# A change to a kernel

A Trainium2 kernel in raw Bass. Each change is traced through the code before it is run; then its result is given, and at the end why.

## The inputs

From the reference program:

~~~python
D_MODEL = 1024
BATCH = 1
SEQ = 1024
DEPTH = 1
DEC_BATCH = 8
DEC_SEQ = 8
PAST_LEN = 1024
PAGE_SIZE = 128
D_ATTN = D_MODEL // 2
D_SSM = D_MODEL - D_ATTN
H_A = 4
DV = D_ATTN // H_A
DQK = DV // 2
Q_BLOCK = 128
SSM_CH = 16
SSM_GROUPS = D_SSM // SSM_CH
SSM_P = 64
PEER_HEADS = 8
PEER_KEYS = 128
PEER_EXPERTS = PEER_KEYS * PEER_KEYS
PEER_TOPK = 16
PEER_DKEY = 256
PEER_DHALF = PEER_DKEY // 2
PEER_BLOCK = 128
ALPHA = (2.0 * DEPTH) ** 0.25
BETA = (8.0 * DEPTH) ** -0.25
EPS = 1e-5
MASK_VALUE = -1e30
kernel_name = "hymba_diffattn_s5_peer_step"
~~~

The reference program's inputs, by name, type and shape:

~~~text
x_prompt: float32 [1, 1024, 1024]
x_sample: float32 [8, 8, 1024]
cache_k: float32 [1, 80, 128, 4, 2, 64]
cache_v: float32 [1, 80, 128, 4, 128]
state_ssm_re: float32 [1, 8, 32, 64]
state_ssm_im: float32 [1, 8, 32, 64]
page_table: int32 [8, 8]
w_in: float32 [1, 1024, 2048]
lambda_q1: float32 [1, 64]
lambda_k1: float32 [1, 64]
lambda_q2: float32 [1, 64]
lambda_k2: float32 [1, 64]
attn_subln_g: float32 [1, 128]
ssm_lambda_re: float32 [1, 32, 64]
ssm_lambda_im: float32 [1, 32, 64]
ssm_log_dt: float32 [1, 32]
ssm_b_re: float32 [1, 32, 64, 16]
ssm_b_im: float32 [1, 32, 64, 16]
ssm_c_re: float32 [1, 32, 16, 64]
ssm_c_im: float32 [1, 32, 16, 64]
ssm_d: float32 [1, 32, 16]
ssm_w_glu: float32 [1, 512, 512]
ssm_b_glu: float32 [1, 512]
w_out: float32 [1, 1024, 1024]
ln1_g: float32 [1, 1024]
ln1_b: float32 [1, 1024]
peer_w_q: float32 [1, 1024, 2048]
peer_q_g: float32 [1, 256]
peer_sub_keys: float32 [1, 8, 2, 128, 128]
peer_u: float32 [1, 16384, 1024]
peer_v: float32 [1, 16384, 1024]
ln2_g: float32 [1, 1024]
ln2_b: float32 [1, 1024]
~~~

## The kernel

This version passes the check below. Parts that the changes do not touch are left out, as marked.

~~~python
import math
from contextlib import ExitStack
import numpy as np
import concourse.bass as bass
from concourse import mybir
from concourse.alu_op_type import AluOpType as ALU
F32 = mybir.dt.float32
I32 = mybir.dt.int32
U32 = mybir.dt.uint32
ACT = mybir.ActivationFunctionType
X = mybir.AxisListType.X
P = 128
DM = 1024
KC = DM // P
SEQ = 1024
NT = SEQ // P
DB, DS = 8, 8
SR = DB * DS
TR = SEQ + SR
DA = 512
H = 4
DQ = 64
DV = 128
G, C, SP_ = 32, 16, 64
GP = G // 2
L = 8
NCH = SEQ // L
NC = NCH + DB
PAST = 1024
PG = 8
EH = 8
TOP = 16
NK = EH * TOP
NKEY = 128
EPS = 1e-5
ALPHA = 2.0 ** 0.25
LAM_INIT = 0.8 - 0.6 * math.exp(0.0)
SLOPE = [2.0 ** (-8.0 * (h + 1) / H) for h in range(H)]
QSCALE = [DQ ** -0.5 / s for s in SLOPE]
MASKED = -1e34
LOW = -3.0e38
WB = SEQ - P
RING = 6
# ... lines 44 to 46 left out
MAGIC = 12582912.0
class Steps:
    def __init__(self, eng, sem):
        self.eng, self.sem, self.n = eng, sem, 0
    def __call__(self, ins):
        self.n += 1
        ins.then_inc(self.sem, 1)
        self.eng.wait_ge(self.sem, self.n)
    def restart(self):
        self.eng.sem_clear(self.sem)
        self.n = 0
def build(nc, a, o):
    top = ExitStack()
    with top:
        def alloc(ctx):
            def sb(name, shape, dt=F32):
                return ctx.enter_context(nc.sbuf_tensor(name, shape, dt))
            return sb
        sems = {}
        def sem(name):
            if name not in sems:
                sems[name] = top.enter_context(nc.semaphore(name))
            return sems[name]
        sb = alloc(top)
        ident = sb("ident", [P, P])
        kT = sb("kT", [P, H, TR])
        vrows = sb("vrows", [P, NT + 1, DA])
        neglam = sb("neglam", [P, 1])
        psum = top.enter_context(nc.psum_tensor("psum", [P, 8, 512], F32))
        bank = [psum[:, i, :] for i in range(8)]
        scr_q = nc.dram_tensor("scr_q", (P, H, TR), F32, kind="Internal").ap()
        scr_s = nc.dram_tensor("scr_s", (P, H, TR), F32, kind="Internal").ap()
        scr_u = nc.dram_tensor("scr_u", (G, C, L, NC), F32, kind="Internal").ap()
        scr_y = nc.dram_tensor("scr_y", (G, C, L, NC), F32, kind="Internal").ap()
        startup(nc, a, o, alloc, sem, ident, kT, vrows, neglam, bank, scr_q, scr_u, scr_y, scr_s)
        trunk(nc, a, o, alloc, sem, ident, kT, vrows, neglam, bank, psum, scr_q, scr_s)
def startup(nc, a, o, alloc, sem, ident, kT, vrows, neglam, bank, scr_q, scr_u, scr_y, scr_s):
    with ExitStack() as ctx:
        sb = alloc(ctx)
# ... lines 86 to 100 left out
        BB = sb("BB", [P, 2, GP, C])
        bigA = sb("bigA", [P, G * P])
        bigB = sb("bigB", [P, 2 * GP * NC])
        CP = sb("CP", [P, 2, GP, L + 1, C])
        EX = sb("EX", [P, 2, GP, NCH])
# ... lines 106 to 108 left out
        BP = bigA[:, :].rearrange("p (n i j c) -> p n i j c", n=2, i=GP, j=L)
        T = bigA[:, :].rearrange("p (g c) -> p g c", g=G)
        W = bigB[:, 0:2 * GP * P].rearrange("p (i n c) -> p i n c", i=GP, n=2)
        HP = bigB[:, :].rearrange("p (n i c) -> p n i c", n=2, i=GP)
        K0 = tAB[0:C, :, :].rearrange("c a b -> c (a b)").rearrange("c (g m d) -> c g m d", g=G, m=L)
        V = kT[:, :, :].rearrange("p h t -> p (h t)").rearrange("p (n i c) -> p n i c", n=2, i=GP)
        U = vrows[:, :, :].rearrange("p t n -> p (t n)")[:, 0:G * NC].rearrange("p (g n) -> p g n", g=G)
# ... lines 116 to 125 left out
        CHUNK = [(0, 384), (384, 384), (768, TR - 768)]
        BLOCKS = [6, 7, 0, 1, 2, 3, 4, 5]
        U0, Q0, K_0, G0, V_0 = 0, 12, 24, 42, 62
        def rows_of(t):
            return P if t < NT else SR
        def glu_block(b):
            return (32 * b, 32) if b < 4 else (NCH, DB)
        def w_slot(i):
            return w[:, i % 3, :, :], f"w_in{i % 3}", 16 * (i // 3 + 1)
        with nc.Block() as block:
            @block.sync
            def _(sp):
                def w_load(i):
                    if i >= 3:
                        sp.wait_ge(sem("w_done"), i - 2)
                    sp.dma_start(w[:, i % 3, :, :], a["w_in"][BLOCKS[i]]).then_inc(sem(f"w_in{i % 3}"), 16)
                def x_load(c):
                    t0, n = CHUNK[c]
                    sp.dma_start(xT[:, :, t0:t0 + n], a["x_T"][:, :, t0:t0 + n]).then_inc(sem(f"xT_in{c}"), 16)
                def k_out(n):
                    blk, t = divmod(n, NT + 1)
                    rows = rows_of(t)
                    dst = k_rows[t * P:t * P + P, :] if t < NT else ks_rows
                    sp.wait_ge(sem("k_row"), n + 1)
                    sp.dma_start(dst[:, 256 * blk:256 * blk + 256], krow[:rows, n % 3, :]).then_inc(sem(f"k_out{n % 3}"), 16)
                def v_out(n):
                    blk, t = divmod(n, NT + 1)
                    rows = rows_of(t)
                    dst = v_rows[t * P:t * P + P, :] if t < NT else vs_rows
                    sp.wait_ge(sem("v_row"), n + 1)
                    sp.dma_start(dst[:, 256 * blk:256 * blk + 256], vrows[:rows, t, 256 * blk:256 * blk + 256])\
                      .then_inc(sem("v_out"), 16)
# ... lines 158 to 225 left out
            @block.gpsimd
            def _(pool):
                pool.memset(ident[:, :], 0.0).then_inc(sem("id0"), 1)
                pool.wait_ge(sem("id0"), 1)
                pool.affine_select(out=ident[:, :], in_=ident[:, :], compare_op=ALU.not_equal, fill=1.0,
                                   base=0, pattern=[[-1, P]], channel_multiplier=1).then_inc(sem("ident"), 1)
                pool.wait_ge(sem("ss_Wps"), 8)
                pool.memset(T, 0.0).then_inc(sem("T_zero"), 1)
            @block.tensor
            def _(pe):
                def ring(n):
                    if n >= 4:
                        pe.wait_ge(sem("z_ev"), n - 3)
                    return bank[n % 4]
                def columns(n, i, q, c):
                    slot, name, value = w_slot(i)
                    t0, cols = CHUNK[c]
                    pe.wait_ge(sem(name), value)
                    pe.wait_ge(sem(f"xT_in{c}"), 16)
                    out = ring(n)
                    for k in range(KC):
                        last = pe.matmul(out[:, 0:cols], slot[:, k, P * (q % 2):P * (q % 2) + P], xT[:, k, t0:t0 + cols],
                                         start=k == 0, stop=k == KC - 1)
                    last.then_inc(sem("z_ps"), 1)
                def rows(n, i, t):
                    slot, name, value = w_slot(i)
                    pe.wait_ge(sem(name), value)
                    r = rows_of(t)
                    out = ring(n)
                    for k in range(KC):
                        last = pe.matmul(out[:r, 0:256], xT[:, k, t * P:t * P + r], slot[:, k, :], start=k == 0, stop=k == KC - 1)
                    last.then_inc(sem("z_ps"), 1)
                def k_columns(n):
                    r = rows_of(n % (NT + 1))
                    pe.wait_ge(sem("k_row"), n + 1)
                    if n < 2:
                        pe.wait_ge(sem("ss_y"), GP // 3 + 1)
                    else:
                        pe.wait_ge(sem("k_Tcopied"), n - 1)
                    for c in range(2):
                        last = pe.transpose(bank[4 + n % 2][:, c * P:c * P + r], krow[:r, n % 3, c * P:(c + 1) * P], ident[:r, :r])
                    last.then_inc(sem("k_T"), 1)
                for n in range(12):
                    columns(U0 + n, n // 6, n // 3, n % 3)
                    if n % 6 == 5:
                        pe.sem_inc(sem("w_done"), 1)
                pe.wait_ge(sem("ident"), 1)
                pe.wait_ge(sem("ss_BP"), 1)
                for r in range(8):
# ... lines 275 to 353 left out
            def _(act):
# ... lines 355 to 359 left out
                act.wait_ge(sem("prm_in"), 32)
                act.activation(s1[:, 3, :], prm[:, 2 * GP:3 * GP], ACT.Exp).then_inc(sem("ss_dt"), 1)
                act.wait_ge(sem("lam_dots"), 1)
                act.activation(lams[:, 2:4], lams[:, 0:2], ACT.Exp).then_inc(sem("lam_exp"), 1)
                act.wait_ge(sem("ss_arg"), 1)
                act.activation(s1[:, 5, :], s1[:, 4, :], ACT.Exp).then_inc(sem("ss_mag"), 1)
                act.wait_ge(sem("ss_arg"), 2)
                act.activation(s1[:, 8, :], s1[:, 7, :], ACT.Sin)
# ... lines 368 to 389 left out
                for i in range(GP):
                    act.wait_ge(sem("ss_Vps"), i + 1)
                    act.activation(V[:, :, i, :], bank[4 + i % 2][:, 0:2 * NC].rearrange("p (n c) -> p n c", n=2),
                                   ACT.Copy).then_inc(sem("ss_Vcopied"), 1)
                for u in range(12, 24):
                    evict(Q0 + u - 12, u, QSCALE[(u - 12) // 3])
# ... lines 396 to 403 left out
                for n in range(2 * (NT + 1)):
                    r = rows_of(n % (NT + 1))
                    act.wait_ge(sem("z_ps"), K_0 + n + 1)
                    if n >= 3:
                        act.wait_ge(sem(f"k_out{n % 3}"), 16 * (n // 3))
                        act.wait_ge(sem("k_T"), n - 2)
                    act.activation(krow[:r, n % 3, :], bank[(K_0 + n) % 4][:r, 0:256], ACT.Copy).then_inc(sem("z_ev"), 1)
                    act.wait_ge(sem("z_ev"), K_0 + n + 1)
                    act.sem_inc(sem("k_row"), 1)
# ... lines 413 to 431 left out
            def _(dve):
                step = Steps(dve, sem("dve_step"))
                tt, ts = dve.tensor_tensor, dve.tensor_scalar
                def cmul(ore, oim, ar, ai, br, bi, shape, neg_im=False):
                    n = int(np.prod(shape))
                    names = " ".join("wxyz"[:len(shape)])
# ... lines 438 to 616 left out
def trunk(nc, a, o, alloc, sem, ident, kT, vrows, neglam, bank, psum, scr_q, scr_s):
    with ExitStack() as ctx:
        sb = alloc(ctx)
# ... lines 620 to 625 left out
        bias = sb("bias", [P, SEQ + DS])
        qT = sb("qT", [P, H, P])
        oT = qT
        sT = sb("sT_t", [P, 4, P])
        E = sb("E", [P, 2 * SEQ])
        aT = sb("aT", [P, KC, P])
        x1 = sb("x1", [P, 2, DM])
        junk = sb("junk", [P, DM], mybir.dt.bfloat16)
        UV = sb("UV", [P, RING, 2 * DM])
        D = sb("D", [P, RING, SR])
        id2 = sb("id2", [P, SR])
        small = sb("small", [P, 64])
# ... lines 638 to 647 left out
        it = sb("it", [P, 2 * EH, TOP], U32)
# ... lines 649 to 654 left out
        icur = sb("icur", [P, 2, NK], U32)
        iot_i = sc2[:, 0:TOP].bitcast(I32)
        iot = sb("iot", [P, TOP])
        acts = sb("acts", [P, RING])
        ge = sb("ge", [P, RING])
        wge = sb("wge", [P, RING])
        qbd = sb("qbd", [P, H, 64])
        vnew = sc[0:DS, :, :].rearrange("p a b -> p (a b)")
        PTn = sb("PTn", [DS, 64])
        sel = sb("sel", [64, P])
        rowc = sb("rowc", [64, 8])
        headm = sb("headm", [64, H])
        wm = sb("wm", [64, DS])
        rowi = sb("rowi", [64, 2], I32)
        pages = sb("pages", [1, DB * PG], I32)
        Kst = wq[:, :, :, :].rearrange("p s k n -> p s (k n)").rearrange("p s (g n) -> p s g n", n=DA)
        Ef = E[:, :]
        def S2(c, nk):
            return psum[:, 2 * c:2 * c + 2, :].rearrange("p b n -> p (b n)")[:, 0:nk]
        y_prompt = o[0].rearrange("b t d -> (b t) d")
        y_sample = o[1].rearrange("b t d -> (b t) d")
# ... lines 676 to 678 left out
        def wait(eng, name, value):
            if value > 0:
                eng.wait_ge(sem(name), value)
        def steps(t):
            return NK if t < NT else NK // 2
        def rows_of(t):
            return P if t < NT else SR
        def number(t, k):
            return NK * t + k
        def order(t):
            return range(EH) if t < NT else (0, 4, 1, 5, 2, 6, 3, 7)
        def groups(t):
            return ((0, 1), (1, 3), (3, 8)) if t < NT else ((0, 2), (2, 4), (4, 8))
        def group_of(t, k):
            p = k // TOP if t < NT else 2 * (k // TOP)
            return next(g for g, (p0, p1) in enumerate(groups(t)) if p < p1)
        def column(t, k):
            return k if t < NT else 2 * (k - k % TOP) + k % TOP
        def landed(n):
            return f"uv_in{n % RING}", 16 * (n // RING + 1)
        def sp_pages(sp, b, kind, half):
            for pg in range(4 * half, 4 * half + 4):
                page = sp.value_load(pages[0:1, PG * b + pg:PG * b + pg + 1], min_val=0, max_val=ku.shape[0] - 1)
                src, dst, name = (ku, Kst[:, pg // 4, pg % 4, :], f"s_K{half}") if kind == "k" else \
                    (vu, vrows[:, pg, :], "s_V")
                sp.dma_start(dst, src[bass.ds(page, 1), :, :].rearrange("g t n -> (g t) n")).then_inc(sem(name), 16)
        def sp_front(sp, t):
            wait(sp, "h_ready", 2 * t)
            rows = rows_of(t)
            sp.dma_start(qT[:, :, :rows], scr_q[:, :, t * P:t * P + rows]).then_inc(sem("q_in"), 16)
            sp.dma_start(sT[:, :, :rows], scr_s[:, :, t * P:t * P + rows]).then_inc(sem("sT_in"), 16)
            if t == NT:
# ... lines 711 to 714 left out
                for b in range(DB):
                    wait(sp, "s_O", b)
                    sp_pages(sp, b, "v", 0)
                    sp_pages(sp, b, "v", 1)
                    if b == 0:
                        wait(sp, "topk_done", EH * NT)
                    sp.dma_start(vnew, vrows[DS * b:DS * b + DS, NT, :]).then_inc(sem("vnew_in"), 16)
                    if b < DB - 1:
                        for half in range(2):
# ... lines 724 to 726 left out
            wait(sp, "y_out3", 16 * (t - 1))
            sp.dma_start(x1[:, t % 2, :], a["x_all"][t * P:(t + 1) * P, :]).then_inc(sem("xin"), 16)
            if t == 0:
                sp.dma_start(w_out[:, :, :], a["w_out"][0].rearrange("(k p) n -> p k n", p=P)).then_inc(sem("w_out_in"), 16)
# ... lines 731 to 737 left out
        def sp_spread(sp, g):
            if g == 0:
                wait(sp, "x1_ready", NT + 1)
                sp.dma_start(x1[SR:P, NT % 2, :], x1[0:SR, NT % 2, :]).then_inc(sem("spread"), 16)
            p0, p1 = groups(NT)[g]
            wait(sp, "cur_ready", 3 * NT + g + 1)
            for cur in (icur, gcur):
                pairs = cur[:, NT % 2, TOP * p0:TOP * p1].rearrange("p (q s k) -> p s q k", s=2, k=TOP)
                sp.dma_start(pairs[SR:P, 0, :, :], pairs[0:SR, 1, :, :]).then_inc(sem("spread"), 16)
        def pool_gather(pool, t, k):
            n = number(t, k)
            g = group_of(t, k)
            wait(pool, "cur_ready", 3 * t + g + 1)
            if t == NT:
                wait(pool, "spread", 16 + 32 * (g + 1))
            wait(pool, "vsum_done", n - RING + 1)
            pool.indirect_dma_start(out=UV[:, n % RING, :], out_offset=None, in_=table,
                                    in_offset=bass.IndirectOffsetOnAxis(ap=icur[:, t % 2, column(t, k):column(t, k) + 1], axis=0))\
                .then_inc(sem(f"uv_in{n % RING}"), 16)
        def pe_scores(pe, t, h):
            wait(pe, "q_in", 16 * t + 16)
            if h == 0:
                wait(pe, "sc_ready", EH * t)
            wait(pe, "aT_ready", 4 * t + h)
            nk = P * (t + 1)
            for c in range(2):
                for k0 in range(0, nk, 512):
                    n = min(512, nk - k0)
                    last = pe.matmul(bank[2 * c + k0 // 512][:, 0:n], qT[64 * c:64 * c + 64, h, :],
                                     kT[64 * c:64 * c + 64, h, k0:k0 + n], start=True, stop=True)
            last.then_inc(sem("scores"), 1)
        def pe_map_columns(pe, t, h):
            wait(pe, "map_ready", 4 * t + h + 1)
            nk = P * (t + 1)
            for j in range(t + 1):
                last = pe.transpose(bank[j // 4][:, j % 4 * P:(j % 4 + 1) * P], Ef[:, nk + j * P:nk + (j + 1) * P], ident[:, :])
            last.then_inc(sem("aT_ps"), 1)
        def pe_values(pe, t, h):
            wait(pe, "aT_ready", 4 * t + h + 1)
            for j in range(t + 1):
                last = pe.matmul(bank[4][:, h * DV:(h + 1) * DV], aT[:, j, :], vrows[:, j, h * DV:(h + 1) * DV],
                                 start=j == 0, stop=j == t)
            last.then_inc(sem("o_ready"), 1)
        def pe_sample_keys(pe, b, r):
            for pg in (2 * r, 2 * r + 1):
                if pg % 4 == 0:
                    wait(pe, f"s_K{pg // 4}", 64 * (b + 1))
                wait(pe, "s_KT", 8 * b + pg - 1)
                for h in range(H):
                    last = pe.transpose(bank[(3, 5)[pg % 2]][:, h * P:(h + 1) * P],
                                        Kst[:, pg // 4, pg % 4, h * P:(h + 1) * P], ident[:, :])
                last.then_inc(sem("s_KTps"), 1)
        def pe_sample_scores(pe, b, half):
            if half == 0:
                wait(pe, "q_in", 16 * NT + 16)
                wait(pe, "s_KT", 8 * b + 8)
                wait(pe, "s_qbd", b + 1)
                wait(pe, "s_Om", b)
            for e, (k0, n) in list(enumerate(((0, 512), (512, 512), (SEQ + DS * b, DS))))[half:2 * half + 1]:
                for h in range(H):
                    last = pe.matmul(bank[e][0:64, 0:n], qbd[:, h, :], kT[:, h, k0:k0 + n], start=h == 0, stop=h == H - 1)
            if half:
                last.then_inc(sem("s_scores"), 1)
        def pe_sample_map(pe, b):
            wait(pe, "s_exp", b + 1)
            for pg in range(PG):
                pe.transpose(bank[0][:, 64 * pg:64 * pg + 64], Ef[0:64, P * pg:P * pg + P], ident[0:64, 0:64])
            pe.transpose(bank[1][0:DS, 0:64], Ef[0:64, SEQ:SEQ + DS], ident[0:64, 0:64]).then_inc(sem("s_PTps"), 1)
        def pe_sample_values(pe, b):
            wait(pe, "s_PT", b + 1)
            wait(pe, "s_V", 128 * (b + 1))
            wait(pe, "vnew_in", 16 * (b + 1))
            for pg in range(PG):
                pe.matmul(bank[2][0:64, :], aT[:, pg, 0:64], vrows[:, pg, :], start=pg == 0, stop=False)
            pe.matmul(bank[2][0:64, :], PTn[:, :], vnew, start=False, stop=True).then_inc(sem("s_O"), 1)
        def pe_sample_sum(pe, b):
            wait(pe, "s_Om", b + 1)
            pe.matmul(bank[4][0:64, :], sel[:, 56 - DS * b:120 - DS * b], Ef[0:64, SEQ + 16:SEQ + 16 + DA],
                      start=b == 0, stop=b == DB - 1).then_inc(sem("s_acc"), 1)
        def pe_output(pe, t, r):
            rows = rows_of(t)
            if r == 3:
                wait(pe, "on_ready", t + 1)
                for h in range(H):
                    last = pe.transpose(bank[5][:, h * P:h * P + rows], Ef[:rows, h * P:(h + 1) * P], ident[:rows, :rows])
                last.then_inc(sem("oT_ps"), 1)
            if r in (5, 6):
                wait(pe, "oT_ready", t + 1)
                wait(pe, "sT_in", 16 * t + 16)
                wait(pe, "w_out_in", 16)
                e = r - 5
                for k in range(KC):
                    cols = (oT if k < 4 else sT)[:, k % 4, :rows]
                    last = pe.matmul(bank[e][:rows, :], cols, w_out[:, k, 512 * e:512 * e + 512],
                                     start=k == 0, stop=k == KC - 1)
                last.then_inc(sem("h_ready"), 1)
            if r == 13:
                wait(pe, "x1_ready", t + 1)
                for k in range(KC):
                    last = pe.transpose(bank[2 + k // 4][:, k % 4 * P:k % 4 * P + rows], x1[:rows, t % 2, k * P:(k + 1) * P],
                                        ident[:rows, :rows])
                last.then_inc(sem("x1T_ps"), 1)
# ... lines 840 to 916 left out
        def act_sample(act, b, r):
            if b < DB and r < 4:
                for pg in (2 * r, 2 * r + 1):
                    if pg == 0:
                        wait(act, "s_scores", b)
                    wait(act, "s_KTps", 8 * b + pg + 1)
                    act.activation(kT[:, :, pg * P:(pg + 1) * P], bank[(3, 5)[pg % 2]][:, :].rearrange("p (h t) -> p h t", h=H),
                                   ACT.Copy).then_inc(sem("s_KT"), 1)
            if 1 <= b <= DB and r == 0:
                wait(act, "s_max", b)
                act.activation(Ef[0:64, 0:SEQ + DS], Ef[0:64, 0:SEQ + DS], ACT.Exp, bias=small[0:64, 2:3],
                               accum_out=small[0:64, 4:5]).then_inc(sem("s_exp"), 1)
            if 1 <= b <= DB and r == 1:
                wait(act, "s_PTps", b)
                act.activation(aT[:, :, 0:64], bank[0][:, :].rearrange("p (g r) -> p g r", g=PG), ACT.Copy)
                act.activation(PTn[:, :], bank[1][0:DS, 0:64], ACT.Copy).then_inc(sem("s_PT"), 1)
        def act_output(act, t, r):
            rows = rows_of(t)
            if r == 1:
                wait(act, "ss_ready", t + 1)
                act.activation(small[:rows, 12:16], small[:rows, 8:12], ACT.Sqrt).then_inc(sem("sr_ready"), 1)
            if r == 10:
                wait(act, "var_ready", t + 1)
                act.activation(small[:rows, 17:18], small[:rows, 16:17], ACT.Sqrt).then_inc(sem("sd_ready"), 1)
            if r == 14:
                wait(act, "x1T_ps", t + 1)
                for e in range(2):
                    last = act.activation(aT[:, 4 * e:4 * e + 4, :rows],
                                          bank[2 + e][:, :].rearrange("p (k t) -> p k t", k=4)[:, :, :rows], ACT.Copy)
                last.then_inc(sem("x1T_ready"), 1)
        def act_head(act, t, e, r):
            n = EH * t + e
            rows = rows_of(t)
            if r == 1:
# ... lines 951 to 953 left out
                wait(act, "q_sq", n + 1)
                act.activation(qh[:rows, :], bank[4][:rows, 0:2 * NKEY], ACT.Copy).then_inc(sem("q_copied"), 1)
            if r == 3:
                wait(act, "qT_ps", n + 1)
                act.activation(qTh[:, :, :rows], bank[5][:, 0:2 * P].rearrange("p (c t) -> p c t", c=2)[:, :, :rows], ACT.Copy)\
                   .then_inc(sem("qT_ready"), 1)
            if r == 5:
                wait(act, "sc_ps", n + 1)
                wait(act, "topk_done", n - 1)
                act.activation(sc[:rows, e % 2, :], bank[0][:rows, 0:2 * NKEY], ACT.Copy).then_inc(sem("sc_ready"), 1)
        def act_combine(act, t, g, r):
            rows = rows_of(t)
            p0, p1 = groups(t)[g]
            if r == 1:
                wait(act, "qs_ready", 3 * t + g + 1)
                act.activation(small[:rows, 40 + p0:40 + p1], small[:rows, 32 + p0:32 + p1], ACT.Sqrt).then_inc(sem("qr_ready"), 1)
            if r == 3:
                wait(act, "lg_ready", 3 * t + g + 1)
                act.activation(gcur[:rows, t % 2, TOP * p0:TOP * p1].rearrange("p (e k) -> p e k", k=TOP), best[:rows, p0:p1, :],
                               ACT.Exp).then_inc(sem("ex_ready"), 1)
        def act_front(act, t, f):
            if t < NT:
                h, r = divmod(f, AT)
                if h < H:
                    act_attention(act, t, h, r)
            else:
                act_sample(act, *divmod(f, ST))
            act_output(act, t, f - base(t))
            for e, r in heads_at(t, f):
                act_head(act, t, e, r)
            for g in range(3):
                act_combine(act, t, g, f - combine_at(t, g))
        def act_expert(act, t, k):
            n = number(t, k)
            j = n % RING
            wait(act, "dot_done", n + 1)
            act.activation(ge[:, j:j + 1], acts[:, j:j + 1], ACT.Gelu).then_inc(sem("gelu_done"), 1)
            wait(act, "gelu_done", n + 1)
            act.activation(wge[:, j:j + 1], ge[:, j:j + 1], ACT.Copy, scale=gcur[:, t % 2, column(t, k):column(t, k) + 1])\
               .then_inc(sem("gated"), 1)
            wait(act, "gated", n + 1)
            act.activation(D[:, j, :], id2[:, :], ACT.Copy, scale=wge[:, j:j + 1])\
               .then_inc(sem("diag_done"), 1)
        def act_finish(act, t, part):
            if part == 0:
                wait(act, "var2_ready", t + 1)
                rows = rows_of(t)
                act.activation(small[:rows, 19:20], small[:rows, 18:19], ACT.Sqrt).then_inc(sem("sd2_ready"), 1)
            if part == 1:
                wait(act, "y_ready", t + 1)
                dst = y_prompt[t * P:(t + 1) * P, :] if t < NT else y_sample
                act.dma_start(dst, x1[:rows_of(t), t % 2, :]).then_inc(sem("y_out3"), 16)
        def dve_attention(dve, step, t, h, r):
            nk = P * (t + 1)
            if r in (2, 3):
# ... lines 1009 to 1014 left out
                if c:
                    dve.tensor_scalar(small[:, 2:4], small[:, 0:2], -1.0, None, ALU.mult).then_inc(sem("max_ready"), 1)
            if r == 6:
                wait(dve, "exp_ready", 4 * t + h + 1)
                step(dve.reciprocal(small[:, 6:8], small[:, 4:6]))
                step(dve.tensor_scalar(small[:, 7:8], small[:, 7:8], neglam[:, 0:1], None, ALU.mult))
                step(dve.tensor_scalar(Ef[:, 0:nk], Ef[:, 0:nk], small[:, 6:7], None, ALU.mult))
            if r == 7:
                dve.scalar_tensor_tensor(out=Ef[:, nk:2 * nk], in0=Ef[:, nk:2 * nk], scalar=small[:, 7:8], in1=Ef[:, 0:nk],
                                         op0=ALU.mult, op1=ALU.add).then_inc(sem("map_ready"), 1)
        def dve_sample_setup(dve, step):
            wait(dve, "aT_ps", 4 * NT)
            step(dve.tensor_scalar(bias[0:64, 0:WB], bias[0:64, 0:WB], rowc[:, 6:7], None, ALU.add))
            step(dve.tensor_scalar(bias[0:64, WB:SEQ], bias[0:64, WB - P:WB], float(P), None, ALU.add))
            step(dve.tensor_scalar(bias[0:64, SEQ:], iot[0:64, 0:DS], rowc[:, 0:1], None, ALU.subtract))
            step(dve.tensor_scalar(wm[:, 0:DS], bias[0:64, SEQ:], 0.0, MASKED, ALU.is_gt, ALU.mult))
            step(dve.tensor_tensor(bias[0:64, SEQ:], bias[0:64, SEQ:], wm[:, 0:DS], ALU.add))
        def dve_sample(dve, step, b, r):
            if b < DB and r == 0:
                wait(dve, "q_in", 16 * NT + 16)
                wait(dve, "s_scores", b)
                flat = qbd[:, :, :].rearrange("p h r -> p (h r)")
                for c in range(2):
                    for h in range(H):
                        last = dve.tensor_copy(flat[64 * c:64 * c + 64, 80 * h + DS * c:80 * h + DS * c + DS],
                                               qT[64 * c:64 * c + 64, h, DS * b:DS * b + DS])
                last.then_inc(sem("s_qbd"), 1)
            if b < DB and r == 5:
                wait(dve, "s_acc", b)
                wait(dve, "s_scores", b + 1)
                S = psum[0:64, 0:3, :].rearrange("p b n -> p (b n)")[:, 0:SEQ + DS]
                step(dve.tensor_tensor(Ef[0:64, 0:SEQ + DS], S, bias[0:64, :], ALU.add))
                step(dve.tensor_scalar(Ef[0:64, 0:SEQ + DS], Ef[0:64, 0:SEQ + DS], rowc[:, 1:2], None, ALU.mult))
                step(dve.reduce_max(small[0:64, 0:1], Ef[0:64, 0:SEQ + DS], X))
                dve.tensor_scalar(small[0:64, 2:3], small[0:64, 0:1], -1.0, None, ALU.mult).then_inc(sem("s_max"), 1)
            if 1 <= b <= DB and r == 1:
                wait(dve, "s_exp", b)
                step(dve.reciprocal(small[0:64, 6:7], small[0:64, 4:5]))
                step(dve.tensor_scalar(small[0:64, 6:7], small[0:64, 6:7], rowc[:, 2:3], None, ALU.mult))
                step(dve.tensor_scalar(wm[:, 0:H], headm[:, :], small[0:64, 6:7], None, ALU.mult))
            if 1 <= b <= DB and r == 3:
                wait(dve, "s_O", b)
                dve.tensor_tensor(Ef[0:64, SEQ + 16:SEQ + 16 + DA].rearrange("p (h v) -> p h v", h=H),
                                  bank[2][0:64, :].rearrange("p (h v) -> p h v", h=H),
                                  wm[:, 0:H].rearrange("p (h u) -> p h u", u=1).broadcast_to((64, H, DV)), ALU.mult)\
                   .then_inc(sem("s_Om"), 1)
        def layer_norm(dve, step, x, rows, gain, stats, agg, col, var_sem, sd_sem, n, part):
            if part == 0:
                for e in range(2):
                    ins = dve.bn_stats(stats[:rows, e, :], x[:rows, 512 * e:512 * e + 512])
                step(ins)
                step(dve.bn_aggr(agg[:rows, :], stats[:rows, :, :].rearrange("p a b -> p (a b)")))
                dve.tensor_scalar(small[:rows, col:col + 1], agg[:rows, 1:2], EPS, None, ALU.add).then_inc(sem(var_sem), 1)
            if part == 1:
                wait(dve, sd_sem, n)
                step(dve.reciprocal(small[:rows, col + 1:col + 2], small[:rows, col + 1:col + 2]))
                step(dve.tensor_scalar(x[:rows, :], x[:rows, :], agg[:rows, 0:1], small[:rows, col + 1:col + 2],
                                       ALU.subtract, ALU.mult))
                wait(dve, "ln_in", 64)
                step(dve.tensor_tensor(x[:rows, :], x[:rows, :], lng[:rows, gain, :], ALU.mult))
            if part == 2:
                return dve.tensor_tensor(x[:rows, :], x[:rows, :], lng[:rows, gain + 1, :], ALU.add)
# ... lines 1077 to 1112 left out
        def dve_topk(dve, step, src, scratch, vals, idxs):
            step(dve.max(vals[:, 0:8], src))
            step(dve.max_index(idxs[:, 0:8], vals[:, 0:8], src))
            step(dve.match_replace(scratch, vals[:, 0:8], src, LOW))
            step(dve.max(vals[:, 8:16], scratch))
            step(dve.max_index(idxs[:, 8:16], vals[:, 8:16], scratch))
# ... lines 1119 to 1142 left out
            def wide(v):
                return v.rearrange("p (e u) -> p e u", u=1).broadcast_to((rows, ng, TOP))
# ... lines 1145 to 1179 left out
        def dve_front(dve, step, t, f):
            if t < NT:
                h, r = divmod(f, AT)
                if h < H:
                    dve_attention(dve, step, t, h, r)
            else:
                if f == 0:
                    dve_sample_setup(dve, step)
                dve_sample(dve, step, *divmod(f, ST))
            dve_output(dve, step, t, f - base(t))
            for e, r in heads_at(t, f):
                dve_head(dve, step, t, e, r)
            for g in range(3):
                dve_combine(dve, step, t, g, f - combine_at(t, g))
        def dve_expert(dve, t, k):
            n = number(t, k)
            dve.wait_ge(sem(landed(n)[0]), landed(n)[1])
            wait(dve, "dot_done", n)
            dve.tensor_tensor_reduce(out=junk[:, :], in0=UV[:, n % RING, 0:DM], in1=x1[:, t % 2, :], scale=1.0,
                                     scalar=0.0, op0=ALU.mult, op1=ALU.add, accum_out=acts[:, n % RING:n % RING + 1])\
               .then_inc(sem("dot_done"), 1)
# ... lines 1201 to 1213 left out
        def dve_finish(dve, step, t, part):
            ins = layer_norm(dve, step, x1[:, t % 2, :], rows_of(t), 2, bn2, mv2, 18, "var2_ready", "sd2_ready", t + 1, part)
            if part == 2:
                ins.then_inc(sem("y_ready"), 1)
        AT = 12
        ST = 6
        def base(t):
            return 4 * AT if t < NT else ST * DB + 6
        def heads_from(t, e):
            return base(t) + 15 + (5 if t < NT else 4) * e
        def heads_at(t, f):
            return [(e, f - heads_from(t, e)) for e in range(EH) if 0 <= f - heads_from(t, e) < 10]
        def combine_at(t, g):
            return heads_from(t, groups(t)[g][1] - 1) + 10
        def lead(t):
            return combine_at(t, 0) + 5
        def fronts(t, k):
            own = [(t, lead(t) + k)]
            return own + [(t + 1, k - NK + lead(t + 1))] if t < NT and k >= NK - lead(t + 1) else own
        with nc.Block() as block:
            @block.sync
            def _(sp):
                sp.dma_start(pages[:, :], a["page_table"].rearrange("(o b) g -> o (b g)", o=1)).then_inc(sem("pages_in"), 16)
                sp.dma_start(keysT[:, :, :], a["peer_keys"]).then_inc(sem("keys_in"), 16)
                with nc.allow_non_contiguous_dma(reason="1 KB in all"):
                    sp.dma_start(gk[:, :], a["peer_q_g"][0].rearrange("(c d) -> d c", c=2)).then_inc(sem("keys_in"), 16)
                sp.dma_start(subg[:, :], a["attn_subln_g"][0, :].partition_broadcast(P)).then_inc(sem("keys_in"), 16)
                for t in range(NT + 1):
                    sp_front(sp, t)
                sp_spread(sp, 1)
                sp_spread(sp, 2)
                sp.wait_ge(sem("y_out3"), 16 * (NT + 1))
            @block.gpsimd
            def _(pool):
                pool.iota(Ef[:, 0:SEQ].bitcast(I32), [[1, SEQ]], base=P - SEQ, channel_multiplier=-1).then_inc(sem("iota"), 1)
                pool.iota(iot_i, [[1, TOP]], base=0, channel_multiplier=0).then_inc(sem("iota"), 1)
                pool.iota(rowi[:, :], [[0, 2]], base=0, channel_multiplier=1).then_inc(sem("iota"), 1)
                pool.memset(qbd[:, :, :], 0.0).then_inc(sem("iota"), 1)
                for t in range(NT + 1):
                    for k in range(steps(t)):
                        pool_gather(pool, t, k)
            @block.tensor
            def _(pe):
                for f in range(lead(0)):
                    pe_front(pe, 0, f)
                for t in range(NT + 1):
                    for k in range(steps(t)):
                        for u, f in fronts(t, k):
                            pe_front(pe, u, f)
                        pe_expert(pe, t, k)
            @block.scalar
            def _(act):
                for f in range(lead(0)):
                    act_front(act, 0, f)
                for t in range(NT + 1):
                    for k in range(steps(t)):
                        act_expert(act, t, k)
                        for u, f in fronts(t, k):
                            act_front(act, u, f)
                        if t and k in (4, 7):
                            act_finish(act, t - 1, (k - 4) // 3)
                act_finish(act, NT, 0)
                act_finish(act, NT, 1)
            @block.vector
            def _(dve):
# ... lines 1279 to 1287 left out
                for c in range(2):
                    ins = dve.tensor_scalar(keysT[:, :, :].rearrange("p (e c) n -> p c e n", c=2)[:, c, :, :],
                                            keysT[:, :, :].rearrange("p (e c) n -> p c e n", c=2)[:, c, :, :],
                                            gk[:, c:c + 1], None, ALU.mult)
                step(ins)
                dve.sem_inc(sem("keys_ready"), 1)
                q, slope, mw, hf, cf, rf = (rowc[:, n:n + 1] for n in range(6))
                step(dve.tensor_copy(rf, rowi[:, 0:1]))
                for dst, sh, mask in ((q, 0, DS - 1), (cf, 3, 1), (hf, 4, H - 1)):
                    step(dve.tensor_scalar(rowi[:, 1:2], rowi[:, 0:1], sh, mask, ALU.arith_shift_right, ALU.bitwise_and))
                    step(dve.tensor_copy(dst, rowi[:, 1:2]))
                step(dve.tensor_tensor(rowc[:, 6:7], rf, q, ALU.subtract))
                step(dve.tensor_scalar(rowc[:, 6:7], rowc[:, 6:7], float(SEQ - P - PAST), None, ALU.add))
                step(dve.tensor_scalar(mw, neglam[0:64, :], -1.0, None, ALU.add))
                step(dve.tensor_scalar(mw, mw, cf, 1.0, ALU.mult, ALU.add))
                step(dve.tensor_scalar(headm[:, :], iot[0:64, 0:H], hf, None, ALU.is_equal))
                step(dve.tensor_scalar(slope, headm[:, 0:1], SLOPE[0], None, ALU.mult))
                for h in range(1, H):
                    step(dve.scalar_tensor_tensor(out=slope, in0=headm[:, h:h + 1], scalar=SLOPE[h], in1=slope,
                                                  op0=ALU.mult, op1=ALU.add))
                step(dve.memset(sel[:, :], 0.0))
                step(dve.tensor_scalar(sel[:, 56:56 + DS], iot[0:64, 0:DS], q, None, ALU.is_equal))
                for f in range(lead(0)):
                    dve_front(dve, step, 0, f)
                for t in range(NT + 1):
# ... lines 1313 to 1323 left out
_INS = ["x_all", "x_T", "cache_k", "cache_v", "page_table", "w_in", "lambdas", "attn_subln_g", "ssm_prm", "ssm_d",
        "ssm_w_glu", "ssm_b_glu", "w_out", "ln1_g", "ln1_b", "peer_w_q", "peer_q_g", "peer_keys", "peer_uv",
        "ln2_g", "ln2_b"]
_OUTS = [(1, SEQ, DM), (DB, DS, DM), (1, 1, SEQ, H, 2, DQ), (1, 1, SEQ, H, DV), (1, 1, G, SP_), (1, 1, G, SP_),
         (1, DB, DS, H, 2, DQ), (1, DB, DS, H, DV), (1, DB, G, SP_), (1, DB, G, SP_)]
def kernel(**inputs):
# ... lines 1330 to 1356 left out
    for n in _INS:
        arrays[f"in_{n}"] = data[n]
        ins[n] = nc.dram_tensor(f"in_{n}", data[n].shape, _mybir.dt.from_np(data[n].dtype), kind="ExternalInput").ap()
    outs = [nc.dram_tensor(f"out_{i}", shape, _mybir.dt.float32, kind="ExternalOutput").ap()
# ... lines 1361 to 1365 left out
~~~

## The check

Each version is built for the chip and then run in the instruction-level simulator with its race detector on. The run must end, and the outputs must be finite and agree with the reference within bounds. A version can fail by a data race, a semaphore race, a deadlock, NaN or inf, wrong values, a read of memory that it has not written, or a refusal by the build. The simulator fills memory that was never written with NaN and refuses most reads of bytes that still belong to an earlier tile.

## Change 1, to the kernel above

~~~diff
--- before.py
+++ after.py
@@ -658,17 +658,18 @@
         acts = sb("acts", [P, RING])
         ge = sb("ge", [P, RING])
         wge = sb("wge", [P, RING])
-        qbd = sb("qbd", [P, H, 64])
+        qbd = sb("qbd", [P, H, 32])
         vnew = sc[0:DS, :, :].rearrange("p a b -> p (a b)")
-        PTn = sb("PTn", [DS, 64])
-        sel = sb("sel", [64, P])
-        rowc = sb("rowc", [64, 8])
-        headm = sb("headm", [64, H])
-        wm = sb("wm", [64, DS])
-        rowi = sb("rowi", [64, 2], I32)
+        PTn = sb("PTn", [DS, P])
+        sel = sb("sel", [P, P])
+        rowc = sb("rowc", [P, 8])
+        headm = sb("headm", [P, H])
+        wm = sb("wm", [P, DS])
+        rowi = sb("rowi", [P, 2], I32)
         pages = sb("pages", [1, DB * PG], I32)
         Kst = wq[:, :, :, :].rearrange("p s k n -> p s (k n)").rearrange("p s (g n) -> p s g n", n=DA)
         Ef = E[:, :]
+        Om = E[:, SEQ + 16:SEQ + 16 + DA]
         def S2(c, nk):
             return psum[:, 2 * c:2 * c + 2, :].rearrange("p b n -> p (b n)")[:, 0:nk]
         y_prompt = o[0].rearrange("b t d -> (b t) d")
@@ -795,24 +796,29 @@
                 wait(pe, "s_Om", b)
             for e, (k0, n) in list(enumerate(((0, 512), (512, 512), (SEQ + DS * b, DS))))[half:2 * half + 1]:
                 for h in range(H):
-                    last = pe.matmul(bank[e][0:64, 0:n], qbd[:, h, :], kT[:, h, k0:k0 + n], start=h == 0, stop=h == H - 1)
+                    last = pe.matmul(bank[e][32 * h:32 * h + 32, 0:n], qbd[:, h, :], kT[:, h, k0:k0 + n], start=True, stop=True)
             if half:
                 last.then_inc(sem("s_scores"), 1)
         def pe_sample_map(pe, b):
             wait(pe, "s_exp", b + 1)
             for pg in range(PG):
-                pe.transpose(bank[0][:, 64 * pg:64 * pg + 64], Ef[0:64, P * pg:P * pg + P], ident[0:64, 0:64])
-            pe.transpose(bank[1][0:DS, 0:64], Ef[0:64, SEQ:SEQ + DS], ident[0:64, 0:64]).then_inc(sem("s_PTps"), 1)
+                pe.transpose(bank[pg // 4][:, pg % 4 * P:(pg % 4 + 1) * P], Ef[:, P * pg:P * pg + P], ident[:, :])
+            pe.transpose(bank[2][0:DS, 0:P], Ef[:, SEQ:SEQ + DS], ident[:, :]).then_inc(sem("s_PTps"), 1)
         def pe_sample_values(pe, b):
             wait(pe, "s_PT", b + 1)
             wait(pe, "s_V", 128 * (b + 1))
             wait(pe, "vnew_in", 16 * (b + 1))
             for pg in range(PG):
-                pe.matmul(bank[2][0:64, :], aT[:, pg, 0:64], vrows[:, pg, :], start=pg == 0, stop=False)
-            pe.matmul(bank[2][0:64, :], PTn[:, :], vnew, start=False, stop=True).then_inc(sem("s_O"), 1)
+                for h in range(H):
+                    pe.matmul(bank[2][32 * h:32 * h + 32, 0:DV], aT[:, pg, 32 * h:32 * h + 32], vrows[:, pg, h * DV:(h + 1) * DV],
+                              start=pg == 0, stop=False)
+            for h in range(H):
+                last = pe.matmul(bank[2][32 * h:32 * h + 32, 0:DV], PTn[:, 32 * h:32 * h + 32], vnew[:, h * DV:(h + 1) * DV],
+                                 start=False, stop=True)
+            last.then_inc(sem("s_O"), 1)
         def pe_sample_sum(pe, b):
             wait(pe, "s_Om", b + 1)
-            pe.matmul(bank[4][0:64, :], sel[:, 56 - DS * b:120 - DS * b], Ef[0:64, SEQ + 16:SEQ + 16 + DA],
+            pe.matmul(bank[4][0:64, :], sel[:, 56 - DS * b:120 - DS * b], Om,
                       start=b == 0, stop=b == DB - 1).then_inc(sem("s_acc"), 1)
         def pe_output(pe, t, r):
             rows = rows_of(t)
@@ -924,12 +930,13 @@
                                    ACT.Copy).then_inc(sem("s_KT"), 1)
             if 1 <= b <= DB and r == 0:
                 wait(act, "s_max", b)
-                act.activation(Ef[0:64, 0:SEQ + DS], Ef[0:64, 0:SEQ + DS], ACT.Exp, bias=small[0:64, 2:3],
-                               accum_out=small[0:64, 4:5]).then_inc(sem("s_exp"), 1)
+                act.activation(Ef[:, 0:SEQ + DS], Ef[:, 0:SEQ + DS], ACT.Exp, bias=small[:, 2:3],
+                               accum_out=small[:, 4:5]).then_inc(sem("s_exp"), 1)
             if 1 <= b <= DB and r == 1:
                 wait(act, "s_PTps", b)
-                act.activation(aT[:, :, 0:64], bank[0][:, :].rearrange("p (g r) -> p g r", g=PG), ACT.Copy)
-                act.activation(PTn[:, :], bank[1][0:DS, 0:64], ACT.Copy).then_inc(sem("s_PT"), 1)
+                for e in range(2):
+                    act.activation(aT[:, 4 * e:4 * e + 4, :].rearrange("p g r -> p (g r)"), bank[e][:, :], ACT.Copy)
+                act.activation(PTn[:, :], bank[2][0:DS, 0:P], ACT.Copy).then_inc(sem("s_PT"), 1)
         def act_output(act, t, r):
             rows = rows_of(t)
             if r == 1:
@@ -1024,40 +1031,38 @@
                                          op0=ALU.mult, op1=ALU.add).then_inc(sem("map_ready"), 1)
         def dve_sample_setup(dve, step):
             wait(dve, "aT_ps", 4 * NT)
-            step(dve.tensor_scalar(bias[0:64, 0:WB], bias[0:64, 0:WB], rowc[:, 6:7], None, ALU.add))
-            step(dve.tensor_scalar(bias[0:64, WB:SEQ], bias[0:64, WB - P:WB], float(P), None, ALU.add))
-            step(dve.tensor_scalar(bias[0:64, SEQ:], iot[0:64, 0:DS], rowc[:, 0:1], None, ALU.subtract))
-            step(dve.tensor_scalar(wm[:, 0:DS], bias[0:64, SEQ:], 0.0, MASKED, ALU.is_gt, ALU.mult))
-            step(dve.tensor_tensor(bias[0:64, SEQ:], bias[0:64, SEQ:], wm[:, 0:DS], ALU.add))
+            step(dve.tensor_scalar(bias[:, 0:WB], bias[:, 0:WB], rowc[:, 6:7], None, ALU.add))
+            step(dve.tensor_scalar(bias[:, WB:SEQ], bias[:, WB - P:WB], float(P), None, ALU.add))
+            step(dve.tensor_scalar(bias[:, SEQ:], iot[:, 0:DS], rowc[:, 0:1], None, ALU.subtract))
+            step(dve.tensor_scalar(wm[:, 0:DS], bias[:, SEQ:], 0.0, MASKED, ALU.is_gt, ALU.mult))
+            step(dve.tensor_tensor(bias[:, SEQ:], bias[:, SEQ:], wm[:, 0:DS], ALU.add))
+            step(dve.memset(Om, 0.0))
         def dve_sample(dve, step, b, r):
             if b < DB and r == 0:
                 wait(dve, "q_in", 16 * NT + 16)
                 wait(dve, "s_scores", b)
-                flat = qbd[:, :, :].rearrange("p h r -> p (h r)")
                 for c in range(2):
-                    for h in range(H):
-                        last = dve.tensor_copy(flat[64 * c:64 * c + 64, 80 * h + DS * c:80 * h + DS * c + DS],
-                                               qT[64 * c:64 * c + 64, h, DS * b:DS * b + DS])
+                    last = dve.tensor_copy(qbd[64 * c:64 * c + 64, :, DS * c:DS * c + DS],
+                                           qT[64 * c:64 * c + 64, :, DS * b:DS * b + DS])
                 last.then_inc(sem("s_qbd"), 1)
             if b < DB and r == 5:
                 wait(dve, "s_acc", b)
                 wait(dve, "s_scores", b + 1)
-                S = psum[0:64, 0:3, :].rearrange("p b n -> p (b n)")[:, 0:SEQ + DS]
-                step(dve.tensor_tensor(Ef[0:64, 0:SEQ + DS], S, bias[0:64, :], ALU.add))
-                step(dve.tensor_scalar(Ef[0:64, 0:SEQ + DS], Ef[0:64, 0:SEQ + DS], rowc[:, 1:2], None, ALU.mult))
-                step(dve.reduce_max(small[0:64, 0:1], Ef[0:64, 0:SEQ + DS], X))
-                dve.tensor_scalar(small[0:64, 2:3], small[0:64, 0:1], -1.0, None, ALU.mult).then_inc(sem("s_max"), 1)
+                S = psum[:, 0:3, :].rearrange("p b n -> p (b n)")[:, 0:SEQ + DS]
+                step(dve.tensor_tensor(Ef[:, 0:SEQ + DS], S, bias[:, :], ALU.add))
+                step(dve.tensor_scalar(Ef[:, 0:SEQ + DS], Ef[:, 0:SEQ + DS], rowc[:, 1:2], None, ALU.mult))
+                step(dve.reduce_max(small[:, 0:1], Ef[:, 0:SEQ + DS], X))
+                dve.tensor_scalar(small[:, 2:3], small[:, 0:1], -1.0, None, ALU.mult).then_inc(sem("s_max"), 1)
             if 1 <= b <= DB and r == 1:
                 wait(dve, "s_exp", b)
-                step(dve.reciprocal(small[0:64, 6:7], small[0:64, 4:5]))
-                step(dve.tensor_scalar(small[0:64, 6:7], small[0:64, 6:7], rowc[:, 2:3], None, ALU.mult))
-                step(dve.tensor_scalar(wm[:, 0:H], headm[:, :], small[0:64, 6:7], None, ALU.mult))
+                step(dve.reciprocal(small[:, 6:7], small[:, 4:5]))
+                step(dve.tensor_scalar(small[:, 6:7], small[:, 6:7], rowc[:, 2:3], None, ALU.mult))
             if 1 <= b <= DB and r == 3:
                 wait(dve, "s_O", b)
-                dve.tensor_tensor(Ef[0:64, SEQ + 16:SEQ + 16 + DA].rearrange("p (h v) -> p h v", h=H),
-                                  bank[2][0:64, :].rearrange("p (h v) -> p h v", h=H),
-                                  wm[:, 0:H].rearrange("p (h u) -> p h u", u=1).broadcast_to((64, H, DV)), ALU.mult)\
-                   .then_inc(sem("s_Om"), 1)
+                for h in range(H):
+                    last = dve.tensor_scalar(Om[32 * h:32 * h + 32, h * DV:(h + 1) * DV], bank[2][32 * h:32 * h + 32, 0:DV],
+                                             small[32 * h:32 * h + 32, 6:7], None, ALU.mult)
+                last.then_inc(sem("s_Om"), 1)
         def layer_norm(dve, step, x, rows, gain, stats, agg, col, var_sem, sd_sem, n, part):
             if part == 0:
                 for e in range(2):
@@ -1226,7 +1231,7 @@
         def combine_at(t, g):
             return heads_from(t, groups(t)[g][1] - 1) + 10
         def lead(t):
-            return combine_at(t, 0) + 5
+            return combine_at(t, 1) + 5
         def fronts(t, k):
             own = [(t, lead(t) + k)]
             return own + [(t + 1, k - NK + lead(t + 1))] if t < NT and k >= NK - lead(t + 1) else own
@@ -1292,21 +1297,24 @@
                 step(ins)
                 dve.sem_inc(sem("keys_ready"), 1)
                 q, slope, mw, hf, cf, rf = (rowc[:, n:n + 1] for n in range(6))
+                spare = rowc[:, 7:8]
                 step(dve.tensor_copy(rf, rowi[:, 0:1]))
-                for dst, sh, mask in ((q, 0, DS - 1), (cf, 3, 1), (hf, 4, H - 1)):
+                for dst, sh, mask in ((q, 0, DS - 1), (cf, 3, 1), (hf, 5, H - 1), (spare, 4, 1)):
                     step(dve.tensor_scalar(rowi[:, 1:2], rowi[:, 0:1], sh, mask, ALU.arith_shift_right, ALU.bitwise_and))
                     step(dve.tensor_copy(dst, rowi[:, 1:2]))
                 step(dve.tensor_tensor(rowc[:, 6:7], rf, q, ALU.subtract))
                 step(dve.tensor_scalar(rowc[:, 6:7], rowc[:, 6:7], float(SEQ - P - PAST), None, ALU.add))
-                step(dve.tensor_scalar(mw, neglam[0:64, :], -1.0, None, ALU.add))
+                step(dve.tensor_scalar(mw, neglam[:, :], -1.0, None, ALU.add))
                 step(dve.tensor_scalar(mw, mw, cf, 1.0, ALU.mult, ALU.add))
-                step(dve.tensor_scalar(headm[:, :], iot[0:64, 0:H], hf, None, ALU.is_equal))
+                step(dve.tensor_scalar(headm[:, :], iot[:, 0:H], hf, None, ALU.is_equal))
                 step(dve.tensor_scalar(slope, headm[:, 0:1], SLOPE[0], None, ALU.mult))
                 for h in range(1, H):
                     step(dve.scalar_tensor_tensor(out=slope, in0=headm[:, h:h + 1], scalar=SLOPE[h], in1=slope,
                                                   op0=ALU.mult, op1=ALU.add))
                 step(dve.memset(sel[:, :], 0.0))
-                step(dve.tensor_scalar(sel[:, 56:56 + DS], iot[0:64, 0:DS], q, None, ALU.is_equal))
+                step(dve.tensor_scalar(spare, spare, 64.0, None, ALU.mult))
+                step(dve.tensor_tensor(spare, spare, q, ALU.add))
+                step(dve.tensor_scalar(sel[:, 56:56 + DS], iot[:, 0:DS], spare, None, ALU.is_equal))
                 for f in range(lead(0)):
                     dve_front(dve, step, 0, f)
                 for t in range(NT + 1):
~~~

### Trace

1. The hunks, in order.
 - Allocations: `qbd` becomes [P,H,32]; `PTn` is [DS,P]; `sel`, `rowc`, `headm`, `wm`, `rowi` take 128 rows; `Om` names E columns 1040..1551.
 - `pe_sample_scores`: head h goes to quadrant h of banks 0, 1, 2.
 - `pe_sample_map`: full transposes into banks 0, 1 and `bank[2][0:DS, 0:P]`. `pe_sample_values`: per-head matmuls into quadrants of bank 2. `pe_sample_sum`: reads `Om`.
 - `act_sample`: exp on 128 rows, two aT copies, PTn from bank 2.
 - `dve_sample_setup` and `dve_sample`: 128 rows, a memset of `Om`, per-head scaling.
 - `lead(t)`: from `combine_at(t, 0) + 5` to `combine_at(t, 1) + 5`.
 - Row constants: hf shift 5, and a `spare` column of `rowc`, used to fill `sel`.

2. Row layout. `qbd[64c.., :, 8c:8c+8]` puts (h, c, q) at row 32h+8c+q. Row 0 gives h=0, c=0, q=0; row 43 gives hf=1, cf=1, q=3; row 127 gives hf=3, cf=1, q=7, spare=1. A padding row gets spare = 64+q, which equals no iota value 0..7, so its `sel` row is zero. Padding columns of `qbd` come from the Pool memset of the whole tensor, so their scores are 0 and their exp is finite. `rowc[:,6]` on row 127 is 127-7-128 = -8, consistent with the row-iota bias. `neglam` already serves 128-row operands. The layout holds.

3. Could four `start=True` matmuls in one bank clear each other? The Trainium skill's PSUM page bounds the zero region by bank and 32-partition quadrant. Each head owns one quadrant, in the scores and in the value sums. All 128 rows of columns 0..1031 in banks 0..2 are written before DVE reads S. This closes.

4. Is bank 2 safe in the map? DVE has finished reading S there: `s_max`, then `s_exp`, precede the transpose. The values matmuls overwrite bank 2 only after `wait(pe, "s_PT", b + 1)`, which ACT's PTn copy increments after reading it. The prior DVE read of bank 2 is covered by `wait(pe, "s_Om", b)`. The aT view matches: bank e holds pages 4e..4e+3 at 128 columns each.

5. Who writes the off-diagonal blocks of `Om`? `step(dve.memset(Om, 0.0))` does, after `aT_ps` 32 has released tile 7's maps. S uses columns 0..1031 and `Om` starts at 1040. The next `Om` write follows the `s_acc` wait at r=5. The scale `small[:,6:7]` is stepped before use. Storage shrinks slightly: `qbd` loses 512 bytes, `PTn` gains 256.

6. Now `lead`. For t<8, heads start at 63+5e; combines are at 73, 83, 108; lead goes from 78 to 88. For t=8, base is 54, heads start at 69+4e, combines are at 83, 91, 107; lead goes from 88 to 96. Do fronts overlap? Tile t+1<8 starts at k=40, when the own front is at 128. Tile 8 starts at k=32 of tile 7, when the own front is 120, past 108+5. No overlap follows, and the parity slots of `icur` and `gcur` still separate consecutive tiles.

7. What else did the old lead order? For tile 8 the spread transfers share one semaphore. `sp_spread(0)` issues x1, icur and gcur, 3×16 = 48. `sp_spread(1)` and `sp_spread(2)` issue 32 each after `wait(sp, "cur_ready", 3 * NT + g + 1)`, that is 26 and 27. Neither waits on `spread`. Pool waits `16 + 32 * (g + 1)`: 48, 80, 112. The site of the `sp_spread(0)` call is left out.

8. Old schedule for group 1. Combine 1 ran at f=91, so k=91-88=3 of tile 8. DVE had by then passed `dve_expert(8, 0)`, whose `dve.wait_ge(sem(landed(n)[0]), landed(n)[1])` needs gather n=1024. That gather follows Pool's wait for spread ≥ 48. So `cur_ready` 26, and hence the later increments, came after the 48 wait had been met.

9. New schedule for group 1. Combine 1 runs at f=91..95, before lead 96, so at k=123..127 of tile 7. The latest landing DVE has waited for is at most n=1023. No printed wait makes DVE depend on gather 1024. Pool comes to that gather's waits after `vsum_done` 1018 and may still be waiting for 48. After `cur_ready` 26, SP issues the two group 1 transfers, with group 0's three possibly still in flight.

10. Can the transfers of group 1 meet the wait for 48? The Trainium skill's DMA page says each engine posts its +1 independently, and that completion is not FIFO per issuing engine; two transfers sharing a semaphore can fill each other's count. With group 0 partly landed, say 40, eight increments from group 1 reach 48 and Pool gathers through `icur` rows 64..127 that may not have landed. SP's FIFO issue does not close this.

11. Group 2 as well: old k=107-88=19, after gather 16 (n=1040), which carries the wait for 80, had landed. New k=107-96=11, before DVE has waited for n=1040. The transfers for 112 can therefore meet the wait for 80. The same ordering is lost a second time.

12. Could a deadlock come first? All engines share the same `lead`; heads shift by exactly two positions (10 steps of 5, or 8 of 4); the combines move earlier, which only advances `cur_ready`. The waits inside `sp_spread` need only DVE progress. No cycle appears.

13. Weighing: the quadrant rewrite closes at each place followed. The lead move removes the only printed ordering between Pool's `spread` waits and the next group's increments, independent of timing luck. A wait that different increments can meet is the expected first report, with the stale index read as its consequence. The left-out part of `sp_front` could hold a wait, but the `sp_spread` calls shown contain none. The forecast is a semaphore race on `spread`.

Verdict before the run: it fails with a semaphore race (chance of passing: 17 in 100).

### Result

The version failed with a semaphore race.

~~~text
SemaphoreRace: SP (I-4513) increments semaphore 177:spread from 48 to 64 and is not ordered after Pool (I-9641)'s wait for it >= 48, which can be met by SP (I-4506) (incremented it to 16), SP (I-4508) (incremented it to 32), SP (I-4509) (incremented it to 48) and also by SP (I-4508) (incremented it to 32), SP (I-4509) (incremented it to 48) and this update: on hardware the wait may pass after either.
~~~

## Trying a fix

Steps 9 and 10 found this fault: SP's I-4506, I-4508 and I-4509 are group 0's transfers, I-4513 belongs to group 1, and Pool's I-9641 waits for 48. Step 11's wait for 80 needs the same cure. SP must await the earlier groups' full count.

~~~diff
--- before.py
+++ after.py
@@ -741,4 +741,6 @@
                 wait(sp, "x1_ready", NT + 1)
                 sp.dma_start(x1[SR:P, NT % 2, :], x1[0:SR, NT % 2, :]).then_inc(sem("spread"), 16)
+            else:
+                wait(sp, "spread", 16 + 32 * g)
             p0, p1 = groups(NT)[g]
             wait(sp, "cur_ready", 3 * NT + g + 1)
~~~

SP now waits for 48 before group 1 and for 80 before group 2, so each later increment is ordered after every increment that Pool's earlier wait counts. The new waits need only transfers SP has already issued, so they add no cycle. No semaphore or memory is added, and the earlier `lead` stays. The remaining risk is a second fault in the quadrant rewrite or in left-out lines that the race hid. Chance of passing: 85 in 100.

The patched version passed the check.

The passing run confirms that both added waits, for 48 before group 1 and for 80 before group 2, end, and that the reported race is gone; the patched version was not run on a chip. The patch cures the fault and keeps the change whole. It gives up the overlap of one group's transfers with the next group's. That group 0 is issued first rests on the left-out `sp_spread(0)` call. Neither wait was tested alone.

## Why change 1 failed

The deciding rule: an increment that a wait for at least a count did not count, but that could help to meet it, must be ordered after that wait or after the increments the wait counted. After the change neither held for group 1's increments. Before the change the first held: with lead 88, combine 1 fell at k=3 of tile 8, after DVE had needed gather 1024. The Trainium skill's DMA page gives the chip's reason, independent completions, so a chip could read rows that have not landed.

The trace in hindsight. The forecast was right, and for the right cause. Steps 9 and 10 decided it, by showing combine 1 at k=123..127 of tile 7 and the earlier transfers sharing the count.

The leads 88 and 96, waits 48, 80 and 112, and gathers 1024 and 1040 all recount.

Steps 8, 9 and 11 rest on the left-out DVE loop and `dve_combine` for where `cur_ready` is raised; the message supports 9, and the pass of the kernel before the change fits 8. Step 11's second case was not reported; the patched version orders it too, through its wait for 80. The result settles the doubt in steps 7 and 13 about a hidden wait for the reported pair. The patched version keeps the quadrant rewrite and the new lead, and its pass shows that both pass the check.

To carry over. When a change moves work earlier in an interleaved schedule, check each semaphore shared by several DMA transfers for what kept the next group's transfers behind the previous group's wait, or behind the increments which that wait counts. Either order is enough.
